# A change to a kernel

A Trainium2 kernel in raw Bass. Each change is traced through the code before it is run; then its result is given, and at the end why.

## The inputs

From the reference program:

~~~python
D_MODEL = 1024
BATCH = 1
SEQ = 512
DEPTH = 1
DEC_BATCH = 8
DEC_SEQ = 4
PAST_LEN = 1024
PAGE_SIZE = 128
EPS = 1e-6
NEG_INF = -1e30
FORCE_SCORE = 1e4
GDN_HEADS = 4
GDN_DK = 128
GDN_DV = 128
GDN_CONV = 4
GDN_CHUNK = 64
NSA_HEADS = 8
NSA_KV_HEADS = 2
NSA_HD = 64
NSA_GROUP = NSA_HEADS // NSA_KV_HEADS
CMP_BLOCK = 32
SEL_BLOCK = 64
SEL_TOPK = 16
WINDOW = 512
SEL_QBLOCK = 64
WIN_QBLOCK = 128
N_KV_STREAMS = 4
REL_BUCKETS = 32
REL_MAX_DIST = 2048
PEER_HEADS = 8
PEER_NKEYS = 128
PEER_EXPERTS = PEER_NKEYS * PEER_NKEYS
PEER_QDIM = 128
PEER_TOPK = 16
PEER_TBLOCK = 256
GDN_QK = GDN_HEADS * GDN_DK
GDN_V = GDN_HEADS * GDN_DV
GDN_CONV_CH = 2 * GDN_QK + GDN_V
NSA_Q = NSA_HEADS * NSA_HD
NSA_KV = NSA_KV_HEADS * NSA_HD
MIX_WIDTH = GDN_V + NSA_Q
OFF_CONV = 0
OFF_Z = OFF_CONV + GDN_CONV_CH
OFF_B = OFF_Z + GDN_V
OFF_A = OFF_B + GDN_HEADS
OFF_NQ = OFF_A + GDN_HEADS
OFF_NKV = OFF_NQ + NSA_Q
OFF_NWIN = OFF_NKV + N_KV_STREAMS * NSA_KV
~~~

The reference program's inputs, by name, type and shape:

~~~text
x_prompt: float32 [1, 512, 1024]
x_sample: float32 [8, 4, 1024]
cache_nsa_kv: float32 [1, 80, 128, 4, 2, 64]
page_table: int32 [8, 8]
state_win_kv: float32 [1, 8, 512, 2, 2, 64]
state_conv: float32 [1, 8, 3, 1536]
state_gdn: float32 [1, 8, 4, 128, 128]
norm1: float32 [1, 1024]
w_in: float32 [1, 1024, 3360]
gdn_conv_w: float32 [1, 4, 1536]
gdn_a_log: float32 [1, 4]
gdn_dt_bias: float32 [1, 4]
gdn_norm: float32 [1, 128]
nsa_q_norm: float32 [1, 64]
nsa_k_norm: float32 [1, 3, 64]
rel_bias: float32 [32, 8]
w_o: float32 [1, 1024, 1024]
norm2: float32 [1, 1024]
peer_wq: float32 [1, 1024, 1024]
peer_subkeys: float32 [1, 8, 2, 128, 64]
peer_u: float32 [1, 16384, 1024]
peer_v: float32 [1, 16384, 1024]
~~~

## The kernel

This version passes the check below. Parts that the changes do not touch are left out, as marked.

~~~python
from contextlib import ExitStack
import math
import numpy as np
import concourse.bass as bass
from concourse import mybir
F32 = mybir.dt.float32
BF16 = mybir.dt.bfloat16
U32 = mybir.dt.uint32
I32 = mybir.dt.int32
ALU = mybir.AluOpType
ACT = mybir.ActivationFunctionType
AX = mybir.AxisListType
P = 128
D_MODEL = 1024
KD = D_MODEL // P
# ... lines 16 to 58 left out
def project_stage(nc, I, O, S):
    with ExitStack() as ctx:
# ... lines 61 to 63 left out
        xnT = S.mixT
        w_tok, w_in = S.w_tok, S.w_in
        w_conv = a.sb("w_conv", [P, 2, KD, 512])
# ... lines 67 to 72 left out
        acc = [a.ps(f"acc{i}", [P, 512]) for i in range(4)]
# ... lines 74 to 103 left out
        def _(act):
# ... lines 105 to 114 left out
            for j, (kind, m, c) in enumerate(jobs):
                if kind == "t" and c == 0 and m + 1 < TILES:
                    normalise(m + 1)
                if j % 2 == 0:
                    act.wait_ge(mm_ok, j + 1)
                    if kind == "t":
                        n = min(512, COLS - c)
                        act.activation(S.h_tok[0:ROWS[m], m, c:c + n], acc[j % 4][0:ROWS[m], 0:n],
                                       ACT.Copy).then_inc(out_a, 1)
                    else:
                        act.activation(S.conv_in[:, c, TAPS - 1:TAPS - 1 + HALF], acc[j % 4][:, 0:HALF],
                                       ACT.Copy).then_inc(out_a, 1)
        @block.vector
        def _(dve):
            def normalise(m):
# ... lines 130 to 141 left out
                for g in range(2):
                    n = 2 * m + g
                    dve.wait_ge(tp_ok, n + 1)
                    dve.tensor_copy(xnT[:, 4 * g:4 * g + 4, m * P:m * P + r],
                                    tp[n % 2][:, :, 0:r]).then_inc(tp_used, 1)
            normalise(0)
            for j, (kind, m, c) in enumerate(jobs):
                if kind == "t" and c == 0 and m + 1 < TILES:
                    normalise(m + 1)
                if kind == "t" and j % 2 == 1:
                    dve.wait_ge(mm_ok, j + 1)
                    n = min(512, COLS - c)
                    dve.tensor_copy(S.h_tok[0:ROWS[m], m, c:c + n],
                                    acc[j % 4][0:ROWS[m], 0:n]).then_inc(out_v, 1)
                if kind == "c":
                    dve.wait_ge(mm_ok, j + 1)
                    if j % 2 == 1:
                        dve.tensor_copy(S.conv_in[:, c, TAPS - 1:TAPS - 1 + HALF], acc[j % 4][:, 0:HALF])\
# ... lines 160 to 165 left out
        def _(pe):
# ... lines 167 to 179 left out
            for j, (kind, m, c) in enumerate(jobs):
# ... lines 181 to 184 left out
                if kind == "t":
                    n = min(512, COLS - c)
                    pe.wait_ge(tp_used, 2 * m + 2)
                    for k in range(KD):
                        if j == 0:
                            pe.wait_ge(w_in[k], 16)
                        mm = pe.matmul(acc[j % 4][0:ROWS[m], 0:n], xnT[:, k, m * P:m * P + ROWS[m]],
                                       w_tok[:, k, c:c + n], start=(k == 0), stop=(k == KD - 1))
                    mm.then_inc(mm_ok, 1)
                else:
# ... lines 195 to 199 left out
                    for k in range(KD):
                        w = w_conv[:, n % 2, k, c % 4 * P:(c % 4 + 1) * P]
                        pe.matmul(accs[j % 2][:, 0:HALF], w, xnT[:, k, HALF:TOK],
                                  start=(k == 0), stop=(k == KD - 1))
                        mm = pe.matmul(acc[j % 4][:, 0:HALF], w, xnT[:, k, 0:HALF],
                                       start=(k == 0), stop=(k == KD - 1))
# ... lines 206 to 208 left out
def masks_stage(nc, I, O, S):
    with ExitStack() as ctx:
# ... lines 211 to 223 left out
        def _(sp):
# ... lines 225 to 228 left out
            for k in range(KD):
# ... lines 230 to 394 left out
def delta_stage(nc, I, O, S):
# ... lines 396 to 398 left out
    with ExitStack() as ctx:
# ... lines 400 to 412 left out
        spare = S.mixT[:, GH:KD, :].rearrange("p c t -> p (c t)")
# ... lines 414 to 421 left out
        flat, at = S.conv_in[:, :, :].rearrange("p c w -> p (c w)"), DEC_BATCH * GH * P
# ... lines 423 to 439 left out
        before = [max([i for i in range(q) if items[i][1] == items[q][1]], default=None) if q else None
                  for q in range(len(items))]
# ... lines 442 to 573 left out
        def _(act):
# ... lines 575 to 618 left out
            for m in range(TILES):
                r = ROWS[m]
                act.wait_ge(ogT_mm, m + 1)
                act.activation(S.mixT[:, 0:GH, m * P:m * P + r], pb[m % 2][:, :, 0:r], ACT.Copy).then_inc(og_out, 1)
# ... lines 623 to 1064 left out
def attend_prompt_stage(nc, I, O, S, ex, m, n0, n1):
    nk, nb, nt = (m + 1) * P, 4 * (m + 1), m + 1
    at = lambda i: n0 + int((n1 - n0) * i / (NH + 2))
    with ExitStack() as ctx:
# ... lines 1069 to 1101 left out
        def _(pool):
            if m == 0:
                pool.iota(row[:, :], [[0, 1]], base=0, channel_multiplier=1).then_inc(row_ok, 1)
            else:
                ex.pool(pool, n1)
        @block.tensor
        def _(pe):
# ... lines 1109 to 1159 left out
            ex.pe(pe, n1)
        @block.vector
        def _(dve):
# ... lines 1163 to 1222 left out
            ex.dve(dve, n1)
        @block.scalar
        def _(act):
# ... lines 1226 to 1250 left out
            act.activation(S.mixT[:, GH:KD, m * P:(m + 1) * P], p_t[0][:, :, :], ACT.Copy).then_inc(ex.mixed, 1)
            ex.act(act, n1)
def attend_sample_stage(nc, I, O, S, ex, n0, n1):
# ... lines 1254 to 1260 left out
    at = lambda bb, i: n0 + int((n1 - n0) * (bb + i) / GROUPS_OF)
    with ExitStack() as ctx:
# ... lines 1263 to 1300 left out
        def _(pool):
# ... lines 1302 to 1310 left out
            ex.pool(pool, n1)
# ... lines 1312 to 1459 left out
        def _(act):
            for bb in range(GROUPS_OF):
# ... lines 1462 to 1476 left out
                for par in range(2):
                    rows = slice(par * HD, (par + 1) * HD)
                    src = p_t[0][rows, 0, 0:R].rearrange("p (b j q t) -> p q j b t", b=NQB, j=4, q=2, t=DEC_SEQ)
                    last = act.activation(S.mixT[rows, GH:KD, c0:c0 + NQB * DEC_SEQ].rearrange(
# ... lines 1481 to 1496 left out
CHUNKS, W_SLOTS = 2 * KD, 4
class Experts:
    def __init__(self, nc, ctx, I, O, S):
        self.I, self.O, self.S = I, O, S
# ... lines 1501 to 1580 left out
            j = n - A_LAG
            if 0 <= j < UNITS and self.on_dve(j):
                m, k = self.tile(j)
                s, i = j % SLOTS, sum(self.on_dve(i) for i in range(j))
                dve.wait_ge(self.w_ok, j // BATCH + 1)
                if i:
                    dve.wait_ge(self.v_added, i)
                dve.scalar_tensor_tensor(out=self.hres[:, m % 2, :], in0=self.uv[:, s, D_MODEL:],
                                         scalar=self.w[:, j // BATCH % 4, j % BATCH:j % BATCH + 1],
                                         in1=self.hres[:, m % 2, :], op0=ALU.mult, op1=ALU.add)\
                    .then_inc(self.v_added, 1)
            for m in range(TILES):
                if n == self.last(m) - 1 + Y_LAG:
                    r = ROWS[m]
                    ours = [j for j in range(self.last(m)) if not self.on_dve(j)]
                    adds = self.last(m) - len(ours)
                    if adds:
                        dve.wait_ge(self.v_added, adds)
                    if not ours or self.tile(ours[-1])[0] < m:
                        dve.sem_inc(self.y_ok, 1)
                        continue
                    dve.wait_ge(self.v_used, len(ours))
                    dve.tensor_tensor(self.hres[0:r, m % 2, :], self.out[0:r, :, :].rearrange("p a b -> p (a b)"),
                                      self.hres[0:r, m % 2, :], ALU.add).then_inc(self.y_ok, 1)
        self.n_dve = max(upto, self.n_dve)
    def act(self, act, upto):
        for n in range(self.n_act, upto):
            b = n // BATCH
            if n < UNITS and n % BATCH == BATCH - 1:
                act.wait_ge(self.dot_ok, BATCH * (b + 1))
                if b >= 2:
                    act.wait_ge(self.w_ok, b - 1)
                act.activation(self.ge[:, b % 2, :], self.dots[:, b % 2, :], ACT.Gelu).then_inc(self.ge_ok, 1)
            j = n - D_LAG
            if 0 <= j < UNITS and not self.on_dve(j):
                m, k = self.tile(j)
                i = sum(not self.on_dve(i) for i in range(j))
                act.wait_ge(self.w_ok, j // BATCH + 1)
                if i == 0:
                    act.wait_ge(self.spread_ok, 1)
                if i >= D_SLOTS:
                    act.wait_ge(self.v_used, i - D_SLOTS + 1)
                r = ROWS[m]
                shape = self.S.ident[:, :] if m < TILES - 1 else self.spread[:, :]
                act.activation(self.diag[:, i % D_SLOTS, 0:r], shape, ACT.Copy,
                               scale=self.w[:, j // BATCH % 4, j % BATCH:j % BATCH + 1]).then_inc(self.diag_ok, 1)
        self.n_act = max(upto, self.n_act)
    def pe(self, pe, upto):
        for n in range(self.n_pe, upto):
            j = n - C_LAG
            if 0 <= j < UNITS and not self.on_dve(j):
                m, k = self.tile(j)
                ours = [i for i in range(self.last(m) - self.size(m), self.last(m)) if not self.on_dve(i)]
                r, s = ROWS[m], j % SLOTS
                i = sum(not self.on_dve(i) for i in range(j))
                pe.wait_ge(self.diag_ok, i + 1)
                pe.wait_ge(self.uv_in[s], 16 * (j // SLOTS + 1))
                if j == ours[0] and m >= 1:
                    pe.wait_ge(self.y_ok, m)
                for half in range(2):
                    c = D_MODEL + half * 512
                    mm = pe.matmul(self.out[0:r, half, :], self.diag[:, i % D_SLOTS, 0:r],
                                   self.uv[:, s, c:c + 512], start=(j == ours[0]), stop=(j == ours[-1]))
                mm.then_inc(self.v_used, 1)
        self.n_pe = max(upto, self.n_pe)
    def weights(self, sp, upto):
        for c in range(self.n_ring, min(upto, CHUNKS * TILES)):
            k, s = c % CHUNKS, c % W_SLOTS
            w = self.I["w_o"][0] if k < KD else self.I["peer_wq"][0]
            if c >= W_SLOTS:
                sp.wait_ge(self.ring_used, c - W_SLOTS + 1)
            sp.dma_start(self.ring[:, s, :], w[k % KD * P:(k % KD + 1) * P, :]).then_inc(self.ring_in[s], 16)
        self.n_ring = max(self.n_ring, min(upto, CHUNKS * TILES))
    def load_x(self, sp, m):
        sp.dma_start(self.hres[0:ROWS[m], m % 2, :], self.I["x_prompt"][0, m * P:(m + 1) * P, :] if m < TILES - 1
                     else self.I["x_sample"].rearrange("b t d -> (b t) d")).then_inc(self.x_in[m % 2], 16)
    def store(self, sp, m):
        dst = self.O["y_prompt"][0, m * P:(m + 1) * P, :] if m < TILES - 1 else \
            self.O["y_sample"].rearrange("b t d -> (b t) d")
        sp.wait_ge(self.y_ok, m + 1)
# ... lines 1661 to 1674 stand in the diff
        n0 = n1
    return out
SHARE = shares()
def route_stage(nc, I, O, S, ex, m, n0, n1):
    r, par = ROWS[m], m % 2
    sample = m == TILES - 1
    if m == 0:
        at = lambda share: n0 + int(max(share - 0.65, 0) / 0.35 * (n1 - n0))
    else:
        at = lambda share: n0 + int(share * (n1 - n0))
    heads = 2 if sample else 4
    with ExitStack() as ctx:
        a = scope(nc, ctx, f"r{m}", light=True)
        xnT = a.sb("xnT", [P, KD, P])
        qT = a.sb("qT", [P, PEERS, P])
        big = a.sb("big", [P, 2 * PEERS * KEYS])
        sc = big[:, :].rearrange("p (i n) -> p i n", n=KEYS)
        q = big[0:r, 0:D_MODEL]
        val = a.sb("val", [P, 2 * heads, TOPK])
        where = a.sb("where", [P, 2 * heads, TOPK], U32)
        wf = a.sb("wf", [P, 2, heads, TOPK])
        top = a.sb("top", [P, heads, TOPK])
        pos = a.sb("pos", [P, heads, TOPK], U32)
        half = a.sb("half", [P, 2, heads, TOPK], U32)
        halff = a.sb("halff", [P, 2, heads, TOPK])
        eid = a.sb("eid", [P, 2, heads, TOPK])
        cand = a.sb("cand", [P, heads, TOPK, TOPK])
        sq, ms, rt, rstd, tot = (a.sb(n, [P, k]) for n, k in (
            ("sq", 1), ("ms", 1), ("rt", 1), ("rstd", 1), ("tot", heads)))
        if sample:
            sc = a.sb("sc", [P, 2 * heads, KEYS])
            sc_in = a.sem("sc_in")
        hres, xn = ex.hres[0:r, par, :], ex.xn[0:r, par, :]
        acc = [a.ps(f"acc{i}", [P, 512]) for i in range(2)]
        tp = [a.ps(f"tp{i}", [P, 4, P]) for i in range(2)]
        pq = [a.ps(f"pq{i}", [P, 512]) for i in range(2)]
        psc = [[b[c][:, :].rearrange("p (h n) -> p h n", n=KEYS) for c in range(2)] for b in (acc, pq)]
        scs = big[:, :].rearrange("p (h c n) -> p h c n", c=2, n=KEYS)
        mm_ok, h_ok, sq_ok, ms_ok, root_ok, xn_ok, tp_mm, xnT_ok = (a.sem(n) for n in (
            "mm_ok", "h_ok", "sq_ok", "ms_ok", "root_ok", "xn_ok", "tp_mm", "xnT_ok"))
        q_mm, qa_ok, qv_ok, qT_mm, qT_ok, sc_mm, sc_ok, top_ok, exp_ok = (a.sem(n) for n in (
            "q_mm", "qa_ok", "qv_ok", "qT_mm", "qT_ok", "sc_mm", "sc_ok", "top_ok", "exp_ok"))
        chain = a.sem("chain")
        block = ctx.enter_context(nc.Block(no_gpsimd_drain=True))
        @block.sync
        def _(sp):
            if m >= 2:
                ex.store(sp, m - 2)
                ex.stored(sp, m - 2)
            if m >= 1:
                ex.load_x(sp, m)
            ex.weights(sp, CHUNKS * (m + 1) + W_SLOTS)
            if sample:
                sp.wait_ge(sc_ok, 4)
                for i in range(QUADRANTS):
                    rows = slice(i * NSAMP, (i + 1) * NSAMP)
                    sp.dma_start(sc[rows, :, :].rearrange("p i n -> p (i n)"), big[0:r, 512 * i:512 * i + 512])\
                        .then_inc(sc_in, 16)
                for i in range(1, QUADRANTS):
                    rows = slice(i * NSAMP, (i + 1) * NSAMP)
                    sp.dma_start(ex.xn[rows, par, :], xn).then_inc(ex.spread_in, 16)
                sp.wait_ge(sc_in, 16 * QUADRANTS)
# ... lines 1737 to 1743 stand in the diff
                    for part in range(2):
# ... lines 1745 to 1766 stand in the diff
                for h in range(4):
                    mm = pe.transpose(tp[g][:, h, 0:r], q[:, (4 * g + h) * P:(4 * g + h + 1) * P], S.ident[0:r, 0:r])
                mm.then_inc(qT_mm, 1)
            if m == 0:
                pe.wait_ge(ex.keys_in, 16)
            pe.wait_ge(qT_ok, 2)
            pe.wait_ge(h_ok, 1)
            for n in range(2):
                for j in range(4):
                    for c in range(2):
                        rows = slice(c * HD, (c + 1) * HD)
                        mm = pe.matmul(psc[n][c][0:r, j, :], qT[rows, 4 * n + j, 0:r], ex.keys[rows, 4 * n + j, :],
                                       start=True, stop=True)
                mm.then_inc(sc_mm, 1)
            ex.pe(pe, n1)
        @block.vector
        def _(dve):
            step = Chain(dve, chain)
# ... lines 1785 to 1791 stand in the diff
                c = slice(part * 512, part * 512 + 512)
                last = dve.tensor_tensor(hres[:, c], acc[part][0:r, :], hres[:, c], ALU.add)
            last.then_inc(h_ok, 1)
            dve.wait_ge(sq_ok, 1)
            dve.tensor_scalar(ms[0:r, :], sq[0:r, :], 1.0 / D_MODEL, EPS, ALU.mult, ALU.add).then_inc(ms_ok, 1)
            dve.wait_ge(root_ok, 1)
            step(dve.reciprocal(rstd[0:r, :], rt[0:r, :]))
            if m == 0:
# ... lines 1800 to 1814 stand in the diff
                    for i in range(n):
                        last = dve.max(vals(i)[:, lo:lo + 8], src(i))
                    step(last)
                    if lo == 0:
                        ex.dve(dve, at3(0))
                    for i in range(n):
                        last = dve.max_index(places(i)[:, lo:lo + 8], vals(i)[:, lo:lo + 8], src(i))
                    step(last)
                    if lo == 0:
                        ex.dve(dve, at3(1))
                        for i in range(n):
                            last = dve.match_replace(src(i), vals(i)[:, 0:8], src(i), FAR)
                        step(last)
                ex.dve(dve, at3(2))
            def picks(g, since, until):
                part = lambda f: at(since + (until - since) * f)
                gate = ex.gate[:, par, heads * TOPK * g:heads * TOPK * (g + 1)].rearrange("p (h k) -> p h k", h=heads)
                pick = ex.pick[:, par, heads * TOPK * g:heads * TOPK * (g + 1)].rearrange("p (h k) -> p h k", h=heads)
                best(lambda i: val[:, i, :], 2 * heads, lambda i: sc[:, 2 * heads * g + i, :], lambda i: where[:, i, :],
                     lambda i: part(0.13 * (i + 1)))
                f = where[:, :, :].rearrange("p (h c) k -> p h c k", c=2)
                dve.tensor_scalar(wf[:, 0, :, :], f[:, :, 0, :], float(KEYS), None, ALU.mult)
                dve.tensor_copy(wf[:, 1, :, :], f[:, :, 1, :])
                v = val[:, :, :].rearrange("p (h c) k -> p h c k", c=2)
                step(dve.tensor_tensor(cand[:, :, :, :], v[:, :, 0, :].unsqueeze(3).to_broadcast(shape),
                                       v[:, :, 1, :].unsqueeze(2).to_broadcast(shape), ALU.add))
                best(lambda h: top[:, h, :], heads, lambda h: cand[:, h, :, :].rearrange("p a b -> p (a b)"),
                     lambda h: pos[:, h, :], lambda i: part(0.4 + 0.1 * (i + 1)))
                if m >= 2 and g == 0:
                    ex.wait_used(dve, ex.last(m - 2) - 1)
                    ex.wait_used(dve, ex.last(m - 2) - 2)
                    ex.wait_used(dve, ex.last(m - 2) - 3)
                step(dve.tensor_tensor(gate, top[:, :, :], top[:, :, 0:1].to_broadcast([P, heads, TOPK]), ALU.subtract))
                dve.sem_inc(top_ok, 1)
                step(dve.tensor_scalar(half[:, 0, :, :], pos[:, :, :], 4, None, ALU.logical_shift_right))
                step(dve.tensor_scalar(half[:, 1, :, :], pos[:, :, :], TOPK - 1, None, ALU.bitwise_and))
                step(dve.tensor_copy(halff[:, :, :, :], half[:, :, :, :]))
                for c in range(2):
                    step(dve.tensor_tensor(cand[:], halff[:, c, :, :].unsqueeze(3).to_broadcast(shape),
                                           S.index16[:, :].unsqueeze(1).unsqueeze(1).to_broadcast(shape), ALU.is_equal))
                    step(dve.tensor_tensor(cand[:], cand[:], wf[:, c, :, :].unsqueeze(2).to_broadcast(shape), ALU.mult))
                    step(dve.tensor_reduce(eid[:, c, :, :], cand[:], AX.X, ALU.add))
                    ex.dve(dve, part(0.8 + 0.1 * c))
                dve.wait_ge(exp_ok, g + 1)
                step(dve.tensor_reduce(tot[:, :], gate, AX.X, ALU.add))
                step(dve.reciprocal(tot[:, :], tot[:, :]))
                step(dve.tensor_tensor(gate, gate, tot[:, :].unsqueeze(2).to_broadcast([P, heads, TOPK]), ALU.mult))
# ... lines 1862 to 1885 stand in the diff
            act.wait_ge(qT_mm, 1)
            act.activation(qT[:, 0:4, 0:r], tp[0][:, :, 0:r], ACT.Copy).then_inc(qT_ok, 1)
            act.wait_ge(qT_mm, 2)
            for n in range(2):
                act.wait_ge(sc_mm, n + 1)
# ... lines 1891 to 1897 stand in the diff
            ex.act(act, n1)
        @block.gpsimd
        def _(pool):
            ex.pool(pool, n1)
def experts_end(nc, ex):
    with ExitStack() as ctx:
        block = ctx.enter_context(nc.Block(no_gpsimd_drain=True))
        end = UNITS + Y_LAG
        @block.sync
        def _(sp):
            for m in range(TILES - 2, TILES):
                ex.store(sp, m)
            for m in range(TILES - 2, TILES):
                ex.stored(sp, m)
        @block.gpsimd
        def _(pool):
            ex.pool(pool, end)
        @block.vector
        def _(dve):
            ex.dve(dve, end)
        @block.scalar
        def _(act):
            ex.act(act, end)
        @block.tensor
        def _(pe):
            ex.pe(pe, end)
def shared_constants(nc, ctx, S):
    a = scope(nc, ctx, "sc")
    S.ident = a.sb("ident", [P, P])
    S.index16 = a.sb("index16", [P, TOPK])
    S.mean = a.sb("mean", [P, 2 * CB - 4])
    S.other_seq = a.sb("other_seq", [P, 4])
    S.peers = a.sb("peers", [P, P])
    S.in_group = a.sb("in_group", [P, 2])
def shared(nc, ctx, S):
    a = scope(nc, ctx, "sh")
    S.ones, S.upper, S.neg_strict, S.neg_upper = (
        a.sb(n, [P, P]) for n in "ones upper neg_strict neg_upper".split())
    S.join = a.sb("join", [P, LEVELS, P])
    S.seq_ones, S.seq_upper, S.seq_neg_strict, S.seq_neg_upper = (
        a.sb(n, [NSAMP, NSAMP]) for n in "seq_ones seq_upper seq_neg_strict seq_neg_upper".split())
    S.seq_pick = a.sb("seq_pick", [NSAMP, DEC_BATCH])
    S.mean_rep = a.sb("mean_rep", [P, TILES - 1, P])
    S.head_rows = a.sb("head_rows", [P, 8])
    S.h_tok = a.sb("h_tok", [P, TILES, COLS])
    S.conv_in = a.sb("conv_in", [P, CT, CW])
def shared_weights(nc, ctx, S):
    a = scope(nc, ctx, "sw")
    S.x, S.gain = a.sb("x", [P, 2, D_MODEL]), a.sb("gain", [P, D_MODEL])
    S.x_in, S.gain_in = [a.sem(f"x_in{i}") for i in range(2)], a.sem("gain_in")
    S.w_tok = a.sb("w_tok", [P, KD, COLS])
    S.w_in = [a.sem(f"w_in{k}") for k in range(KD)]
def shared_delta(nc, ctx, S):
    a = scope(nc, ctx, "sg")
    S.cs = a.sb("cs", [P, CT, TOK])
    S.zs = a.sb("zs", [P, TILES, 512])
    S.nrm = a.sb("nrm", [P, TILES, 8])
def shared_attend(nc, ctx, S):
    a = scope(nc, ctx, "sa", side="right", light=True)
    region = a.sb("region", [P, NH * SEQ + PH * TOK + 2 * SEQ + (TILES - 1) * 2 * P + NH * HD])
    at = NH * SEQ
    S.bias = region[:, 0:at].rearrange("p (h k) -> p h k", h=NH)
    S.qT = region[:, at:at + PH * TOK].rearrange("p (j t) -> p j t", j=PH)
    at += PH * TOK
    S.kT = region[:, at:at + 2 * SEQ].rearrange("p (b t) -> p b t", b=2)
    at += 2 * SEQ
    S.v = region[:, at:at + (TILES - 1) * 2 * P].rearrange("p (m b d) -> p m b d", m=TILES - 1, b=2)
    at += (TILES - 1) * 2 * P
    S.vbd = region[:, at:at + NH * HD].rearrange("p (h d) -> p h d", h=NH)
    S.region = region
    S.kT_new, S.v_new = a.sb("kT_new", [P, 2, NSAMP]), a.sb("v_new", [NSAMP, 2, P])
    S.kcT = a.sb("kcT", [P, GROUPS, NB])
    S.qbd = a.sb("qbd", [P, DEC_BATCH, GROUPS, PH, DEC_SEQ])
    S.gates = a.sb("gates", [P, TILES, 24])
    S.gates_s = a.sb("gates_s", [SEQS * 32, DEC_BATCH // SEQS, 3])
    S.bias_s = a.sb("bias_s", [P, PAST + DEC_SEQ])
    S.bias_w = a.sb("bias_w", [P, WIN])
    S.page_row = a.sb("page_row", [P, DEC_BATCH * PAGES], U32)
def scratch_tensors(nc):
    return {n: nc.dram_tensor(f"scratch_{n}", s, d, kind="Internal").ap() for n, s, d in (
        ("tab", [4, NH, TABLE], F32), ("tabw", [4, NH, WTABLE], F32), ("gates", [DEC_SEQ, DEC_BATCH, 24], F32))}
def mix(nc, ctx, S):
    S.mixT = scope(nc, ctx, "mx").sb("mixT", [P, KD, TOK])
def decoder_step(nc, x_prompt, x_sample, cache_rows, win_rows, page_table, state_win_kv, state_conv, state_gdn,
# ... lines 1982 to 1993 left out
    S = Shared()
    scratch = scratch_tensors(nc)
    with ExitStack() as whole:
# ... lines 1997 to 2010 left out
        ex = Experts(nc, whole, I, O, S)
        n0 = 0
        for stage, m, n1 in PLAN:
            if stage == "attend":
                attend_prompt_stage(nc, I, O, S, ex, m, n0, n1)
            elif stage == "route":
                route_stage(nc, I, O, S, ex, m, n0, n1)
            else:
                attend_sample_stage(nc, I, O, S, ex, n0, n1)
            n0 = n1
# ... lines 2021 to 2054 left out
~~~

## The check

Each version is built for the chip and then run in the instruction-level simulator with its race detector on. The run must end, and the outputs must be finite and agree with the reference within bounds. A version can fail by a data race, a semaphore race, a deadlock, NaN or inf, wrong values, a read of memory that it has not written, or a refusal by the build. The simulator fills memory that was never written with NaN and refuses most reads of bytes that still belong to an earlier tile. The race detector takes semaphore waits and drains, with what follows from them, as order. Queue order serves between TensorE's matmuls and transposes, except in the row-tile case below; on another engine it does not order a compute instruction's write after an earlier compute instruction's read, whatever the distance. It also counts as data races, when nothing orders them, two engines on one PSUM bank and 32-partition quadrant, reads included; two matmuls from different row tiles of one tiling mode into one bank and quadrant; and two Pool instructions in which different Q7 cores both read or both write the same 16 partitions, the cores being counted from each operand's start partition. A wait on an engine's compute instruction covers its earlier compute instructions. Most reads of SBUF or PSUM bytes last written under another tensor's name are refused, padding included.

## Change 1, to the kernel above

~~~diff
--- before.py
+++ after.py
@@ -1661,14 +1661,14 @@
         sp.dma_start(dst, self.hres[0:ROWS[m], m % 2, :]).then_inc(self.y_out[m % 2], 16)
     def stored(self, sp, m):
         sp.wait_ge(self.y_out[m % 2], 16 * (m // 2 + 1))
-PLAN = [("attend", 0, 0), ("route", 0, 24), ("attend", 1, 54), ("route", 1, 114), ("attend", 2, 160), ("route", 2, 220),
-        ("attend", 3, 280), ("route", 3, 340), ("sample", 4, 470), ("route", 4, 500)]
+PLAN = [("attend", 0, 0), ("route", 0, 20), ("attend", 1, 50), ("route", 1, 118), ("attend", 2, 164), ("route", 2, 232),
+        ("attend", 3, 290), ("route", 3, 358), ("sample", 4, 468), ("route", 4, 502)]
 def shares():
     out, n0 = [], 0
     for stage, m, n1 in PLAN + [("end", TILES, UNITS + Y_LAG)]:
         for n in range(n0, n1):
             takes, of = {"attend": (1, 2), "sample": (1, 2), "end": (1, 3)}.get(
-                stage, (2, 3) if n < n0 + 0.3 * (n1 - n0) else (0, 1))
+                stage, (2, 3) if n < n0 + 0.36 * (n1 - n0) else (0, 1))
             j = n - C_LAG
             if 0 <= j < UNITS:
                 out.append(j < SEQ and j % of < takes)
@@ -1737,7 +1737,7 @@
                 sp.wait_ge(ex.spread_in, 16 * (QUADRANTS - 1))
         @block.tensor
         def _(pe):
-            def project(out, lhsT, first):
+            def project(out, lhsT, first, since, until):
                 for k in range(KD):
                     c = CHUNKS * m + first + k
                     pe.wait_ge(ex.ring_in[c % W_SLOTS], 16 * (c // W_SLOTS + 1))
@@ -1745,22 +1745,23 @@
                         mm = pe.matmul(out[part][0:r, :], lhsT(k), ex.ring[:, c % W_SLOTS, part * 512:part * 512 + 512],
                                        start=(k == 0), stop=(k == KD - 1))
                     mm.then_inc(ex.ring_used, 1)
+                    ex.pe(pe, at(since + (until - since) * (k + 1) / KD))
             pe.wait_ge(ex.mixed, m + 1)
-            project(acc, lambda k: S.mixT[:, k, m * P:m * P + r], 0)
+            project(acc, lambda k: S.mixT[:, k, m * P:m * P + r], 0, 0, 0.15)
             pe.wait_ge(ex.ring_used, CHUNKS * m + KD)
             pe.sem_inc(mm_ok, 1)
-            ex.pe(pe, at(0.05))
+            ex.pe(pe, at(0.18))
             pe.wait_ge(xn_ok, 1)
             for g in range(2):
                 for k in range(4):
                     mm = pe.transpose(tp[g][:, k, 0:r], xn[:, (4 * g + k) * P:(4 * g + k + 1) * P], S.ident[0:r, 0:r])
                 mm.then_inc(tp_mm, 1)
-            ex.pe(pe, at(0.13))
+            ex.pe(pe, at(0.2))
             pe.wait_ge(xnT_ok, 2)
-            project(pq, lambda k: xnT[:, k, 0:r], KD)
+            project(pq, lambda k: xnT[:, k, 0:r], KD, 0.2, 0.35)
             pe.wait_ge(ex.ring_used, CHUNKS * (m + 1))
             pe.sem_inc(q_mm, 1)
-            ex.pe(pe, at(0.22))
+            ex.pe(pe, at(0.37))
             pe.wait_ge(qa_ok, 1)
             pe.wait_ge(qv_ok, 1)
             for g in range(2):
@@ -1785,7 +1786,7 @@
             if m == 0:
                 dve.tensor_reduce(ex.spread[:, :], S.ident[:, :].rearrange("p (q t) -> p t q", t=NSAMP), AX.X, ALU.add)\
                     .then_inc(ex.spread_ok, 1)
-            ex.dve(dve, at(0.05))
+            ex.dve(dve, at(0.15))
             dve.wait_ge(mm_ok, 1)
             dve.wait_ge(ex.x_in[par], 16 * (m // 2 + 1))
             for part in range(2):
@@ -1800,15 +1801,15 @@
                 dve.wait_ge(ex.gain_in, 16)
             dve.scalar_tensor_tensor(out=xn, in0=hres, scalar=rstd[0:r, 0:1], in1=ex.gain[0:r, :],
                                      op0=ALU.mult, op1=ALU.mult).then_inc(xn_ok, 1)
-            ex.dve(dve, at(0.13))
+            ex.dve(dve, at(0.18))
             dve.wait_ge(tp_mm, 2)
             dve.tensor_copy(xnT[:, 4:8, 0:r], tp[1][:, :, 0:r]).then_inc(xnT_ok, 1)
-            ex.dve(dve, at(0.22))
+            ex.dve(dve, at(0.35))
             dve.wait_ge(q_mm, 1)
             dve.tensor_copy(q[:, 512:1024], pq[1][0:r, :]).then_inc(qv_ok, 1)
             dve.wait_ge(qT_mm, 2)
             dve.tensor_copy(qT[:, 4:8, 0:r], tp[1][:, :, 0:r]).then_inc(qT_ok, 1)
-            ex.dve(dve, at(0.3))
+            ex.dve(dve, at(0.4))
             shape = [P, heads, TOPK, TOPK]
             def best(vals, n, src, places, at3):
                 for lo in (0, 8):
@@ -1862,24 +1863,24 @@
                 dve.tensor_tensor(pick, eid[:, 0, :, :], eid[:, 1, :, :], ALU.add).then_inc(ex.ready, 1)
             if sample:
                 dve.wait_ge(sc_in, 16 * QUADRANTS)
-                picks(0, 0.3, 1)
+                picks(0, 0.4, 1)
             else:
                 dve.wait_ge(sc_ok, 2)
-                picks(0, 0.3, 0.65)
+                picks(0, 0.4, 0.7)
                 dve.wait_ge(sc_ok, 4)
-                picks(1, 0.65, 1)
+                picks(1, 0.7, 1)
             ex.dve(dve, n1)
         @block.scalar
         def _(act):
-            ex.act(act, at(0.05))
+            ex.act(act, at(0.15))
             act.wait_ge(h_ok, 1)
             act.activation(big[0:r, 0:D_MODEL], hres, ACT.Square, accum_out=sq[0:r, :]).then_inc(sq_ok, 1)
             act.wait_ge(ms_ok, 1)
             act.activation(rt[0:r, :], ms[0:r, :], ACT.Sqrt).then_inc(root_ok, 1)
-            ex.act(act, at(0.13))
+            ex.act(act, at(0.18))
             act.wait_ge(tp_mm, 1)
             act.activation(xnT[:, 0:4, 0:r], tp[0][:, :, 0:r], ACT.Copy).then_inc(xnT_ok, 1)
-            ex.act(act, at(0.22))
+            ex.act(act, at(0.35))
             act.wait_ge(q_mm, 1)
             act.wait_ge(sq_ok, 1)
             act.activation(q[:, 0:512], pq[0][0:r, :], ACT.Copy).then_inc(qa_ok, 1)
@@ -1891,7 +1892,7 @@
                 for c in range(2):
                     act.activation(scs[0:r, 4 * n:4 * n + 4, c, :], psc[n][c][0:r, :, :], ACT.Copy).then_inc(sc_ok, 1)
             for g in range(1 if sample else 2):
-                ex.act(act, at(0.82 if sample else (0.56, 0.92)[g]))
+                ex.act(act, at(0.85 if sample else (0.62, 0.92)[g]))
                 act.wait_ge(top_ok, g + 1)
                 gate = ex.gate[:, par, heads * TOPK * g:heads * TOPK * (g + 1)]
                 act.activation(gate, gate, ACT.Exp).then_inc(exp_ok, 1)
~~~

### Trace

1. Hunks in order.
 - PLAN: new unit bounds. Route 0 runs 0..20, route 1 50..118, route 2 164..232, route 3 290..358, route 4 468..502. `shares()` moves its cut from 0.3 to 0.36, which changes which units are added on DVE and which on PE.
 - `project` takes `since, until` and calls `ex.pe` after each k. It touches PSUM `acc`/`pq`, `self.out`, `diag_ok`, `uv_in`, `y_ok` and `v_used`.
 - PE bounds become 0.18, 0.2 and 0.37. DVE bounds become 0.15, 0.18, 0.35 and 0.4. ACT bounds become 0.15, 0.18, 0.35, then 0.62/0.92 or 0.85.
 - `picks(0, 0.4, 0.7)`, `picks(1, 0.7, 1)`, and `picks(0, 0.4, 1)` for the sample.

2. Accumulation in `project`. Does an expert matmul between two k of one group spoil the group? The groups on `acc[part]` or `pq[part]` open with `start=(k == 0)`, and expert matmuls write `self.out`, another PSUM tensor. The Trainium skill's PSUM page says a first matmul clears bits only in its own 2 KiB bank and the quadrants it writes. `out[0:r, half, :]` with 512 fp32 columns fills a bank per half, and `acc`/`pq` are [P, 512], one bank each. The groups do not meet in a bank as the printed shapes stand. The allocation of `self.out` is left out.

3. Ring counts. `mm.then_inc(ex.ring_used, 1)` still fires once per k, ahead of the new call. For m=1, the first project uses c=16..23, and the wait afterwards is for `CHUNKS * m + KD` = 24. The second ends at 32. The inserted expert instructions increment `v_used`, not `ring_used`. SP's loading waits only on `ring_used`, so it is never held by experts. This count is intact.

4. PE against ACT at the first bounds, m=1, range 68. PE runs to 50+int(10.2)=60 within `project(acc, ...)`. ACT runs `ex.act(act, at(0.15))` = 60 before waiting on `h_ok`. PE then signals `mm_ok` before 50+12=62. ACT gets `h_ok` from DVE, whose requirement on PE is `mm_ok`, already incremented, and it goes on through `ms_ok` to 62. No cycle comes from `at(0.18)`. After `tp_mm`, PE goes to 50+13=63, while ACT and DVE, released by `tp_mm`, go to `at(0.35)`=73. PE in the second project also ends at 73.

5. PE at 0.37 against ACT at 0.35. PE executes up to 50+int(25.16)=75 before `pe.wait_ge(qa_ok, 1)` and the transposes giving `qT_mm`. ACT has reached 73, does the `q` copy, then waits for `qT_mm` 1. So PE may need diagonals of n=73 and 74. PE takes j = n - C_LAG and ACT made j up to 72 - D_LAG. This closes if C_LAG - D_LAG is at least 2; for the sample, range 34, the bounds are 11 and 12, so 1 suffices. The lags' values are left out, and this stays open as a possible cycle, not a certain one.

6. Does a tile boundary reach the same window? `pe.wait_ge(self.y_ok, m)` applies at the first PE unit of a tile, while DVE is also held at 0.35 until `qT_mm` 2. The tile sizes are in left-out `size`/`last`; with 128 units per prompt tile (two groups of 4 heads × 16 picks), boundaries at 128, 256 and 384 lie outside 73..74, 187..188 and 313..314 plus small lags. Nothing is found here.

7. Route 0, where the experts have no earlier picks. `at` is `n0 + int(max(share - 0.65, 0) / 0.35 * (n1 - n0))` with n0=0 and n1=20. All shares up to 0.65 give 0, so projecting, squaring and the PE bounds 0.15 to 0.37 run no unit. Is every bound before the first `ex.ready` still zero?

8. Before the change, `picks(0, 0.3, 0.65)` had bounds 0.3+0.35f, with largest f 0.9, so 0.615, which gives 0. Now `part(f)` = `at(0.4 + 0.3 f)`:
 - val `best`: f = 0.13, 0.26, 0.39, so shares 0.439 to 0.517, giving 0.
 - top `best`: f = 0.5, 0.6, 0.7, so shares 0.55 to 0.61, giving 0.
 - `ex.dve(dve, part(0.8 + 0.1 * c))`, c=0: share 0.64, giving 0.
 - c=1: share 0.67. (0.67 - 0.65)/0.35*20 = 1.14, and int gives 1.
 So DVE runs `ex.dve(dve, 1)`, that is unit n=0, in the middle of `picks(0, ...)`.

9. What is available then? The increment comes later on this queue: after `dve.wait_ge(exp_ok, g + 1)` and the gate division, `dve.tensor_tensor(pick, eid[:, 0, :, :], eid[:, 1, :, :], ALU.add).then_inc(ex.ready, 1)`. With m=0, g=0 this is the first increment of `ex.ready`. Before it `ex.pick` has no expert index of tile 0.

10. What does DVE do at n=0? The opening of `ex.dve` is left out. ACT at `n % BATCH == BATCH - 1` waits `dot_ok` for `BATCH * (b + 1)`, so dots are counted by unit at the matching step n. A dot at n=0 reads the gathered `uv` slot 0 and must wait on its load, as PE does with `pe.wait_ge(self.uv_in[s], 16 * (j // SLOTS + 1))`. The gather is on Pool, `ex.pool(pool, n1)`, and its rows come from `ex.pick`, so Pool must wait for `ex.ready`. Attend 0 offers no earlier units: its PLAN bound is 0 and its Pool branch for m == 0 only issues `iota`.

11. The loop is then: DVE waits for uv slot 0; Pool's gather waits for `ready` 1; `ready` 1 is issued by DVE after that very wait. ACT and PE cannot break it: ACT may finish `exp_ok` for g=0 (its bound `at(0.62)` is 0) and PE has no tile 0 unit to serve. DVE takes instructions in queue order, so it cannot pass the wait.

12. Could the second group be harmed too? `picks(1, 0.7, 1)` starts at unit 2 and runs below 20 units, with 64 units covered by the first ready. That would be fine had the first been issued. For ACT in group 1, `at(0.92)` = int(0.27/0.35*20)=15, with `top_ok` 2 signalled by DVE around `part(0.7)` = share 0.91, int(14.86)=14. ACT may reach a batch ending at n=14 if BATCH divides 15, and DVE's 14 covers n≤13; BATCH is left out. This is secondary.

13. Weighing. The lag question of step 5 may or may not bite, and only from route 1 on. The route 0 cycle is met first, on every schedule, from pure Python arithmetic: share 0.67 crosses the 0.65 threshold on which m=0 relies. Its unseen links are the wait of the dot at n=0 and Pool's wait for `ex.ready`. No earlier race shows. The forecast is that the run stops with DVE, Pool and the rest waiting for ever.

Verdict before the run: it deadlocks (chance of passing: 5 in 100).

### Result

The version deadlocked.

~~~text
DeadlockException: Deadlock detected!
simulate(): machine quiescent with 7 timeline(s) still parked — deadlock:
  Core 0: DVE waits for an instruction of its own.
  Core 0: DVE is stuck at I-3920 (EventSemaphore, just before kernel.py:1569): ex_ready (Sem109) is 0 and must be >= 1. DVE I-3929 (TensorTensor, kernel.py:1863) would add 1, but comes 6 instructions after this wait, on the same engine; 8 more instructions would add to it.
  Core 0: SP is stuck at I-4314 (EventSemaphore): barrier_Pool_Activation_PE_DVE_SP_release (Sem97) is 0 and must be >= 1. PL I-4316 (EventSemaphore, just before kernel.py:57) would add 4, but comes 52 instructions after I-4208, where PL is stuck; 19 more instructions would add to it.
  Core 0: PL is stuck at I-4208 (RegisterMove, just before kernel.py:1555): ex_ready (Sem109) is 0 and must be >= 1. DVE I-3929 (TensorTensor, kernel.py:1863) would add 1, but comes 6 instructions after I-3920, where DVE is stuck; 8 more instructions would add to it.
  Core 0: PE is stuck at I-3752 (EventSemaphore, just before kernel.py:1642): ex_diag_ok (Sem115) is 0 and must be >= 1. ACT I-4141 (Activation, kernel.py:1625) would add 1, but comes 3 instructions after I-4136, where ACT is stuck; 356 more instructions would add to it.
  Core 0: ACT is stuck at I-4136 (Activation, kernel.py:1613): ex_dot_ok (Sem112) is 0 and must be >= 2. DVE I-16276 (ISA, kernel.py:1569) would add 1, but comes 2 instructions after I-3920, where DVE is stuck; 543 more instructions would add to it.
~~~

## Trying a fix

Steps 8 to 11 found it: DVE I-3920 waits for ex_ready (Sem109) >= 1, which DVE I-3929 adds 6 instructions later; Pool's I-4208 waits for the same increment. Tile 0's threshold 0.65 must cover share 0.67; moving it there mends every early bound at once.

~~~diff
--- before.py
+++ after.py
@@ -1680,5 +1680,5 @@
     sample = m == TILES - 1
     if m == 0:
-        at = lambda share: n0 + int(max(share - 0.65, 0) / 0.35 * (n1 - n0))
+        at = lambda share: n0 + int(max(share - 0.67, 0) / 0.33 * (n1 - n0))
     else:
         at = lambda share: n0 + int(share * (n1 - n0))
~~~

Every route 0 bound before the first `ready` is now unit 0. In the second group ACT stops at 15 and DVE at 14, then 18 before `exp_ok`; 0.67 keeps these as they were, so their distance does not grow. The open risk is step 5: from route 1 on, PE's bound 75 passes ACT's and DVE's 73, which the left-out lags must cover. A hidden second deadlock there is possible but less likely. Chance of passing: 77 in 100.

The patched version deadlocked.

~~~text
DeadlockException: Deadlock detected!
simulate(): machine quiescent with 9 timeline(s) still parked — deadlock:
  Core 0: ACT waits for PE, PE waits for ACT.
  Core 0: ACT is stuck at I-6095 (Activation, kernel.py:1888): r1_qT_mm (Sem142) is 0 and must be >= 1. PE I-5287 (Matmult, kernel.py:1769) would add 1, but comes 7 instructions after I-5279, where PE is stuck; 1 more instruction would add to it.
  Core 0: PE is stuck at I-5279 (EventSemaphore, just before kernel.py:1642): ex_diag_ok (Sem115) is 36 and must be >= 37. ACT I-6108 (Activation, kernel.py:1625) would add 1, but comes 9 instructions after I-6095, where ACT is stuck; 320 more instructions would add to it.
[cut]
~~~

### A second try, on top of the first

The first fault is gone: `ex_ready` no longer stops DVE, and the run enters route 1, where the cycle that step 5 left open shows. ACT I-6095 has passed `q_mm` and waits for r1_qT_mm (Sem142) >= 1. PE I-5287, which would add it, comes 7 instructions after PE I-5279, which waits for ex_diag_ok (Sem115) >= 37 and reads 36. ACT I-6108 adds to that, 9 instructions after I-6095. PE has sent `q_mm`, so it stands in `ex.pe(pe, at(0.37))`, up to 50 + int(25.16) = 75, while ACT ended at 50 + int(23.8) = 73. Change 1 set these unequal bounds. Before those transposes PE must run no further than ACT. Lowering PE to 0.35 does so in every route; raising ACT alone would put it ahead of DVE's 0.35. The message is cut.

~~~diff
--- before.py
+++ after.py
@@ -1762,5 +1762,5 @@
             pe.wait_ge(ex.ring_used, CHUNKS * (m + 1))
             pe.sem_inc(q_mm, 1)
-            ex.pe(pe, at(0.37))
+            ex.pe(pe, at(0.35))
             pe.wait_ge(qa_ok, 1)
             pe.wait_ge(qv_ok, 1)
~~~

PE, ACT and DVE now meet at 0.35 before `qT_mm`, a bound PE already reaches inside `project`. The larger PE bounds 0.18 and 0.2 are safe: `mm_ok` and `tp_mm` precede them, so ACT and DVE can advance. After the transposes, `top_ok` is sent before DVE needs `exp_ok`, and ACT's shortfall of a dot is supplied by the next DVE bound. What remains is a left-out lag or a race hidden behind these deadlocks. Chance of passing: 85 in 100.

The patched version passed the check.

The run confirms both patches together (not run on a chip). They cure the two deadlocks. Given up before the transposes are PE's units between 0.35 and 0.37, one in route 1, which run later instead; `project` already reaches 0.35, so the call now runs none. Raising ACT's and DVE's 0.35 to 0.37 would keep them (untested). "Before those transposes PE must run no further than ACT" is too strong: a lead no larger than `C_LAG` - `D_LAG` would pass.

## Why change 1 failed

Two rules decide. An engine may not start a unit before its own later instruction signals that unit's input. In the kernel before the change the largest group 0 share in route 0 was 0.3 + 0.35·0.9 = 0.615, below the threshold 0.65, so the bound was 0.

Before PE signals what ACT waits for, PE may multiply only units whose diagonals ACT has already made; units added on DVE need none. PE uses unit n - `C_LAG` and ACT makes n - `D_LAG`, so a lead of two bounds is safe for any unit left to PE only if `C_LAG` - `D_LAG` is at least 2, and the run shows that it is less. Before the change PE, ACT and DVE all stopped at 0.22 there.

Both rules come from the messages and the code. The Trainium skill's TensorE page calls the ScalarE and VectorE queues strict FIFO and keeps matmuls in program order, so a chip would hang in both places as well (not run).

The trace in hindsight. The first forecast and cause were right: step 8's share 0.67 and step 9's late `ready` decided it. Step 5's open doubt was a second fault, hidden behind the first, and step 13 rightly placed it from route 1 on; the patched version gives PE the same 0.35 bound as ACT. Step 11 is false twice. "DVE waits for uv slot 0": DVE stands at `ex_ready` ≥ 1. "PE has no tile 0 unit to serve": PE is stuck in `ex.pe` at `ex_diag_ok` ≥ 1. Step 12's "starts at unit 2" is false: group 1 would resume at unit 1, its first DVE bound being 5. Step 3's "never held by experts" is false: `ex.pe` now stands between two `ring_used` increments on PE, so an expert wait there delays the next one and with it SP, and from m = 2 SP also waits for `y_ok` in `ex.store` before it loads. Its counts hold. Step 10 guessed at the left-out opening of `ex.dve`. The first message's `ex_dot_ok` ≥ 2 makes BATCH 2, so step 12's doubt about n=14 closes: 14 dots suffice.

To carry over. When the share bounds of interleaved work are retuned, recompute every integer bound of the first stage and check that none admits a unit before the instruction on the same engine that first signals that unit's input. Then check at each handshake that, before an engine signals what its supplier waits for, its bound runs no further ahead of that supplier's than their lags allow.
